# A change to a kernel

A Trainium2 kernel in raw Bass. Each change is traced through the code before it is run; then its result is given, and at the end why.

## The inputs

From the reference program:

~~~python
D_MODEL = 1024
BATCH = 1
SEQ = 512
DEPTH = 2
N_MIXERS = 2
N_A_LAYERS = (DEPTH + 1) // 2
N_B_LAYERS = DEPTH // 2
RMS_EPS = 1e-6
LRU_WIDTH = D_MODEL
LRU_HEADS = 4
LRU_BLOCK = LRU_WIDTH // LRU_HEADS
CONV_WIDTH = 4
LRU_C = 8.0
RWKV_HEAD = 64
RWKV_HEADS = D_MODEL // RWKV_HEAD
DECAY_LORA = 64
AAA_LORA = 64
GATE_LORA = 128
RWKV_GN_EPS = 64e-5
MEM_LEN = 256
MEM_HEADS = 4
MEM_HEAD_DIM = D_MODEL // MEM_HEADS
D_FF = 4 * D_MODEL
DEPTH_2 = 1
N_MEM = 256
EPS = 1e-6
HEAD_DIM = 64
DIL_PATTERNS = ((128, 1), (512, 4), (2048, 16))
N_GROUPS = len(DIL_PATTERNS)
ATTN_SLOTS = 4
ATTN_HEADS = N_GROUPS * ATTN_SLOTS
ATTN_WIDTH = ATTN_HEADS * HEAD_DIM
ATTN_OUT = ATTN_SLOTS * HEAD_DIM
ROT_DIM = HEAD_DIM // 4
ROPE_THETA = 500000.0
CONV_WIDTH_2 = 768
CONV_K = 3
MEM_HEAD_DIM_2 = 128
MEM_WIDTH = MEM_HEADS * MEM_HEAD_DIM_2
N_BRANCH = 3
IN_COLS = sum(IN_SIZES)
IN_SPLITS = tuple(int(c) for c in np.cumsum(IN_SIZES)[:-1])
N_EXPERT_GROUPS = 4
EXPERTS_PER_GROUP = 8
def setup_inputs(seed=0):
    out = dict(first_inputs(seed))
    for name, value in second_inputs(seed + 1).items():
        if name != "x":
            out[name + "_2"] = value
    return out
def setup_inputs(seed=0):
    import zlib
    import numpy as np
    out = dict(_drawn_inputs(seed))
    spreads = {}
    factors = {'a_gate_b': 7.372,
     'b_w1': 8.0,
     'b_w2': 8.0,
     'b_gn_b': 8.0,
     'g_mem_2': 8.0,
     'g_qn_attn_2': 8.0,
     'g_kn_attn_2': 8.0,
     'g_qn_mem_2': 8.0,
     'g_kn_mem_2': 8.0,
     'b_router_group_2': 33.897,
     'b_router_expert_2': 42.78,
     'g_ffn_2': 5.077}
    for name, (base, spread) in spreads.items():
        noise = np.random.default_rng([zlib.crc32(name.encode()), seed]).standard_normal(out[name].shape)
        drawn = base * np.exp(spread * noise) if base else spread * noise
        out[name] = __import__('jax').numpy.asarray(drawn.astype(out[name].dtype))
    for name, factor in factors.items():
        out[name] = (out[name] * factor).astype(out[name].dtype)
    return out
~~~

## The kernel

This version passes the check below. Parts that the changes do not touch are left out, as marked.

~~~python
from contextlib import ExitStack
import numpy as np
import concourse.bass as bass
from concourse import mybir
F32 = mybir.dt.float32
I32 = mybir.dt.int32
F32R = mybir.dt.float32r
U32 = mybir.dt.uint32
ALU = mybir.AluOpType
ACT = mybir.ActivationFunctionType
AX_X = mybir.AxisListType.X
P = 128
D = 1024
T = 512
DT = D // P
TT = T // P
# ... lines 17 to 23 left out
HD = 64
CH = 32
# ... lines 26 to 39 left out
    cols, at = {}, 0
# ... lines 41 to 64 left out
def constants():
    c = {r: np.zeros((P, w), np.float32) for r, w in CWIDTH.items()}
    def put(name, a):
        region, at, n = CCOL[name]
# ... lines 69 to 72 left out
    put("blk", (i[:, None] // HD == i[None] // HD))
    put("reset", (np.arange(T) % CH != 0)[None].repeat(P, 0))
    same = i[:, None] // CH == i[None] // CH
# ... lines 76 to 79 left out
    for h in (0, HD):
# ... lines 81 to 84 left out
    d = i % HD
# ... lines 86 to 102 left out
class Lin:
    def __init__(self, name, src, cols, k=D, kind="chan", evac="act", w=None, rows=TT,
# ... lines 105 to 112 left out
        self.after = after
        self.chunks, self.tiles = [], 0
        for c0 in range(0, cols, w):
# ... lines 116 to 118 left out
            self.tiles += -(-ww // P) if kind == "chan" else rows
        self.rows = rows
# ... lines 121 to 123 left out
SHARED = {
# ... lines 125 to 130 left out
    "rwkv_pair_by_vector": ["strict_ready", "power_turned", "inverse_started", "grams_masked",
                            "rb_kept", "inverse_ready"],
# ... lines 133 to 135 left out
    "rwkv_chunk_by_vector": ["u_ready", "state_summed", "state_ready", "wkv_added"],
    "rwkv_chunk_products": ["u_part_done", "state_part_done", "wkv_done"],
# ... lines 138 to 157 left out
def program(nc, a, out, phases, known):
    ctx = ExitStack()
    with ctx:
# ... lines 161 to 167 left out
        def mark(name, key, by=1):
            s = sem(name)
            given[GROUP.get(name, name)] += by
            assert (name, key) not in marked, (name, key)
            marked[name, key] = given[GROUP.get(name, name)]
            return s, by
        def at(name, key):
            if known is None:
                return sem(name), 1
            v = known[name, key]
            return at(*v) if isinstance(v, tuple) else (sem(name), v)
        def sb(name, shape, dt=F32):
            return ctx.enter_context(nc.sbuf_tensor(name, shape, dt))
        def both(name, shape, pieces=1):
# ... lines 182 to 189 left out
        A, AP = both("A", [P, 7 * 8, T], 7)
# ... lines 191 to 204 left out
        Pc = sb("Pc", [P, 8, T // CH])
        small = sb("small", [P, 256])
        eps_sb = sb("eps_sb", [P, 8])
        BK = ctx.enter_context(nc.psum_tensor("product_banks", [P, 4, T], F32))
        banks = [BK[:, i, :] for i in range(4)]
# ... lines 210 to 215 left out
        S2 = ctx.enter_context(nc.psum_tensor("score_banks", [P, 2, T], F32))
        B6 = ctx.enter_context(nc.psum_tensor("turn_bank", [P, T], F32))
# ... lines 218 to 244 left out
        def memory_plan(i, tag, after=None):
            lin(tag + "k", a.c_w_kv[i][:, 0:D], D, after=after)
            lin(tag + "v", a.c_w_kv[i][:, D:2 * D], D, kind="row", rows=MT, w=256)
# ... lines 248 to 279 left out
        if "C" in phases:
            wi = a.w_in_2[0]
            lin("ck", a.w_mem_kv_2[0][:, 0:512], 512)
            lin("cv", a.w_mem_kv_2[0][:, 512:1024], 512, kind="row", rows=MT, w=256)
# ... lines 284 to 287 left out
            lin("va", wi[:, 1536:2304], 768, kind="row", rows=TT, w=256)
# ... lines 289 to 295 left out
        by_name, tile0, chunk0, tiles, nchunk = {}, {}, {}, [], 0
# ... lines 297 to 309 left out
        def last_use(L, n):
            if L.kind == "gates":
                return L.name, 8 * n + 7
            if L.kind == "row":
                return L.name, (n + 1) * L.rows - 1
# ... lines 315 to 317 left out
        NU_, SIDE = 4 * TT, 3
# ... lines 319 to 341 left out
        for name, free in (("w_o", ("rb_kept", (TT - 1, 7))), ("cx", ("masked", (NU_ - 1, 2)))):
# ... lines 343 to 466 left out
        def side_by_side(pe, L, rhs, n, square):
            s, k_last = split0[L.name], L.kt - 1
            assert L.kt == L.kc
            banks_, weights = [], [weight_parts(s + t) for t in range(SIDE)]
            for k in range(L.kt):
                x_hi, x_lo = rhs(k)
                for t in range(SIDE):
                    if k == 0:
                        pe.wait_ge(*at("weights_split", s + t))
                        banks_.append(bank_for(pe, L.name, t))
                    pe.wait_ge(*at("high_part_ready", (n, k)))
                    hi, lo = weights[t]
                    pe.matmul(banks_[t][:, :], hi[:, k, :], x_hi, start=(k == 0), stop=False)
                    pe.matmul(banks_[t][:, :], lo[:, k, :], x_hi, start=False, stop=False)
# ... lines 481 to 483 left out
                for t in range(SIDE):
                    mm = pe.matmul(banks_[t][:, :], weights[t][0][:, k, :], x_lo, start=False,
# ... lines 486 to 504 left out
        def product_rows(pe, name, lhs, ready, then=lambda t: None):
            L = by_name[name]
            for n, (kg, c0, ww) in enumerate(L.chunks):
                w = slot_of(pe, name, n, L.kc, ww)
                for m in range(L.rows):
                    bank = bank_for(pe, name, n * L.rows + m)
# ... lines 511 to 515 left out
                    mm.then_inc(*mark("products_done", (name, n * L.rows + m)))
                    then(n * L.rows + m)
# ... lines 518 to 564 left out
        def branch_square(act, n, t, src, **kw):
# ... lines 566 to 569 left out
            dst = ACC if t == 0 else SQ[:, 1, :] if t == DT - 1 else S2[:, t % 2, :]
            nc.scalar.activation(dst, src, ACT.Square, **kw).then_inc(
                *mark("squares_ready", (n, t)))
        def branch_add(dve, n, t):
# ... lines 574 to 576 left out
            nc.vector.tensor_tensor(ACC, S2[:, t % 2, :], ACC, ALU.add).then_inc(
# ... lines 578 to 854 left out
        scores = S2.rearrange("p a (b m) -> p (a b) m", b=2)
# ... lines 856 to 865 left out
        def turned_act(act, tag, h, dt):
            for m in range(MT):
# ... lines 868 to 870 left out
                nc.scalar.activation(turned(h, m), (B6 if m == 0 else B7)[:, :], ACT.Copy).then_inc(
# ... lines 872 to 907 left out
        def mix_pe(pe, tag, h, dt):
            pe.wait_ge(*at("probs_normed", (tag, h)))
            pe.wait_ge(*at("products_read_by_act", (tag + "v", by_name[tag + "v"].tiles - 1)))
            for m in range(MT):
                if h:
                    pe.wait_ge(*at("turned_ready", (tag, h - 1, m)))
                for q in range(TT):
                    mm = pe.transpose((B6 if m == 0 else B7)[:, q * P:(q + 1) * P],
# ... lines 916 to 961 left out
        HNORM = [(half[:, 108 + j, :], M, "ones", P, pc("knm")) for j in range(4)] + \
                [(tile(16 + j), T, "ones", P, pc("qnm")) for j in range(4)] + \
                [(tile(j), T, "blk", HD, pc("qn")) for j in range(6)] + \
                [(tile(6 + j), T, "blk", HD, pc("kn")) for j in range(6)]
        HREADY = [("ck", j) for j in range(4)] + [("cq", j) for j in range(4)] + \
                 [("qa", j) for j in range(6)] + [("ka", j) for j in range(6)]
        def hnorm_act(act, lo, hi, between):
# ... lines 969 to 978 left out
            for i in range(lo, hi):
# ... lines 980 to 988 left out
                nc.scalar.activation(TMP[:, i % 2, 0:w], (B6, B7)[i % 2][:, 0:w], ACT.Sqrt,
                                     scale=1.0 / HNORM[i][3], bias=eps_col(EPS)).then_inc(
                    *mark("head_root", i))
        def hnorm_pe(pe, lo, first, last):
            for i in range(lo + first, lo + last + 1):
# ... lines 994 to 1001 left out
                pe.matmul((B6, B7)[i % 2][:, 0:w], cc(HNORM[i][2]), SQ[:, i % 2, 0:w],
# ... lines 1003 to 1033 left out
        def rope_pe(pe):
            for i in range(12):
# ... lines 1036 to 1039 left out
                pe.matmul((B6, B7)[i % 2][:, :], cc("rot"), tile(i), start=True, stop=True).then_inc(
                    *mark("rotated", i))
        def rope_dve(dve):
            dve.wait_ge(*at("sine_ready", 0))
            dve.wait_ge(*at("head_normed", 19))
            for i in range(12):
                dve.wait_ge(*at("rotated", i))
                nc.vector.tensor_tensor(TMP[:, i % 2, :], (B6, B7)[i % 2][:, :], tile(19),
# ... lines 1048 to 1055 left out
        def score_set(i):
            return [BK[:, 0, :], BK[:, 1, :], BK[:, 2, :]] if i % 2 == 0 else \
                [BK[:, 3, :], S2[:, 0, :], S2[:, 1, :]]
# ... lines 1059 to 1087 left out
        def dil_mix_pe(pe, i):
            s, n = UNITS[i]
            pe.wait_ge(*at("dil_normed", i))
            for f, blocks in enumerate(fills(n)):
# ... lines 1092 to 1096 left out
                bank = (B6, B7)[g % 2]
# ... lines 1098 to 1104 left out
            for k, (g, m) in enumerate(blocks):
                pe.wait_ge(*at("dil_turned_read", (i, k // 4)))
                h = 4 * g + s
                mm = pe.matmul(out_, VA[:, m, h * HD:(h + 1) * HD],
# ... lines 1109 to 1154 left out
        def dil_turn_act(act, i):
            s, n = UNITS[i]
            for f, blocks in enumerate(fills(n)):
# ... lines 1158 to 1162 left out
                nc.scalar.activation(unit_turned(i)[:, 4 * f * P:4 * f * P + w],
                                     (B6, B7)[g % 2][:, 0:w], ACT.Copy).then_inc(
# ... lines 1165 to 1343 left out
        def onehot_dve(dve, shifted, n, dst):
            v = TIEV[:, :, 0:n]
            link(dve, nc.vector.tensor_scalar(v, shifted, 0.0, None, ALU.is_equal))
            link(dve, nc.vector.tensor_tensor(
                v, v, cc("tie", 0, n)[:, None, :].broadcast_to([P, 4, n]), ALU.mult))
            link(dve, nc.vector.tensor_reduce(TIEM, v, AX_X, ALU.max))
            link(dve, nc.vector.tensor_tensor(dst, v, TIEM[:, :, None].broadcast_to([P, 4, n]),
                                              ALU.is_equal))
        def wide(v, n):
            return v[:, :, None].broadcast_to([P, 4, n])
        def route_dve(dve):
# ... lines 1355 to 1359 left out
            link(dve, nc.vector.tensor_tensor(
                LG, BK[:, 0, 0:144].rearrange("p (m n) -> p m n", m=4),
                BR[:, None, :].broadcast_to([P, 4, 36]), ALU.add))
# ... lines 1363 to 1367 left out
            link(dve, nc.vector.tensor_tensor(
                PROD, LG[:, :, 4:36].rearrange("p m (g e) -> p m g e", g=4),
                OG[:, :, :, None].broadcast_to([P, 4, 4, 8]), ALU.mult))
# ... lines 1371 to 1381 left out
            for k, o in enumerate((O1, O2)):
                link(dve, nc.vector.tensor_tensor(
                    OE[k], OG[:, :, :, None].broadcast_to([P, 4, 4, 8]),
                    o[:, :, None, :].broadcast_to([P, 4, 4, 8]), ALU.mult))
# ... lines 1386 to 1394 left out
            link(dve, nc.vector.tensor_copy(CNT, BK[:, 1, 128:160]))
# ... lines 1396 to 1403 left out
            ranks = BK[:, 1, 0:128].rearrange("p (m n) -> p m n", m=4)
            link(dve, nc.vector.tensor_scalar(OVER, ranks, float(CAP), float(CAP), ALU.is_ge,
                                              ALU.mult))
            link(dve, nc.vector.tensor_tensor(
                OVER, OVER, JUMP[:, None, :].broadcast_to([P, 4, 32]), ALU.mult))
            link(dve, nc.vector.tensor_tensor(
                DEST, ranks, cc("first")[:, None, :].broadcast_to([P, 4, 32]), ALU.add))
# ... lines 1411 to 1416 left out
            link(dve, nc.vector.tensor_tensor(
                CMP, BEND[:, None, :].broadcast_to([P, NX, NE]),
                cc("extra")[:, :, None].broadcast_to([P, NX, NE]), ALU.is_le))
            link(dve, nc.vector.tensor_reduce(BF_, CMP, AX_X, ALU.add))
            link(dve, nc.vector.tensor_scalar(BF_, BF_, float(P), cc("row"), ALU.mult, ALU.add))
            nc.vector.tensor_copy(wrow[:, 0:NX], BF_).then_inc(*mark("extras_known", 0))
        def route_act(act, prev):
# ... lines 1424 to 1429 left out
            for key, dst in (("h2", HR), ("xr", XR)):
                for m in range(TT):
                    for g in range(2):
                        act.wait_ge(*at("turned", (key, m, g)))
                        nc.scalar.activation(dst[:, m, g * 512:(g + 1) * 512],
                                             (B6, B7)[g][:, :], ACT.Copy).then_inc(
                            *mark("rows_ready", (key, m, g)))
        def turn_rows_pe(pe, src, key, ready):
            for m in range(TT):
                for g in range(2):
                    for r in ready(m, g):
                        pe.wait_ge(*at(*r))
                    for i in range(4):
                        mm = pe.transpose((B6, B7)[g][:, i * P:(i + 1) * P],
                                          src(4 * g + i)[:, m * P:(m + 1) * P], ident)
                    mm.then_inc(*mark("turned", (key, m, g)))
        def route_pe(pe):
# ... lines 1447 to 1449 left out
            for m in range(TT):
                for k in range(8):
                    pe.wait_ge(*at("normed_ready", ("h2", k)))
                    mm = pe.matmul(BK[:, 0, 36 * m:36 * m + 36], hn(k)[:, m * P:(m + 1) * P],
# ... lines 1454 to 1460 left out
            for m in range(TT):
                for k in range(m + 1):
                    pe.matmul(BK[:, 1, 32 * m:32 * m + 32], ones if k < m else cc("tri"),
                              OM[:, k, :], start=(k == 0), stop=(k == m))
            for k in range(TT):
                mm = pe.matmul(BK[:, 1, 128:160], ones, OM[:, k, :], start=(k == 0), stop=(k == 3))
# ... lines 1467 to 1555 left out
        def pair_turn_pe(pe, b):
# ... lines 1557 to 1561 left out
            for g in range(2):
                for i in range(4):
                    mm = pe.transpose((B6, B7)[g][:, i * P:(i + 1) * P],
                                      XS[b % 2][:, 4 * g + i:D:DT], ident)
            mm.then_inc(*mark("pair_rows_turned", b))
        def pair_product_pe(pe, kind, b):
            for h in range(halves(b)):
                unit_ready(pe, (kind, b, h))
            for k in range(8):
                for h in range(halves(b)):
                    r = slice(CAP * h, CAP * h + CAP)
                    mm = pe.matmul(BK[r, 0 if kind == "gate" else 1, :],
# ... lines 1574 to 1587 left out
        def pair_down_pe(pe, b):
# ... lines 1589 to 1591 left out
            for k in range(4):
                mm = pe.transpose(S2[:, 0, k * P:(k + 1) * P], HROW[b % 2][:, k:EF:EF // P], ident)
# ... lines 1594 to 1599 left out
            for n in range(2):
                for k in range(4):
                    for h in range(halves(b)):
                        r = slice(CAP * h, CAP * h + CAP)
                        mm = pe.matmul(BK[r, 2 + n, :],
# ... lines 1605 to 1618 left out
        def pair_rows_act(act, b):
# ... lines 1620 to 1622 left out
            for g in range(2):
                nc.scalar.activation(XT[b % 2][:, g * T:(g + 1) * T], (B6, B7)[g][:, :],
                                     ACT.Copy).then_inc(*mark("pair_rows_ready", (b, g)))
        def pair_silu_act(act, b):
# ... lines 1627 to 1629 left out
            nc.scalar.activation(HROW[b % 2][:, :], BK[:, 0, :], ACT.Silu).then_inc(
                *mark("silu_ready", b))
        def pair_out_act(act, b):
# ... lines 1633 to 1635 left out
            nc.scalar.activation(HT[b % 2], S2[:, 0, :], ACT.Copy).then_inc(
# ... lines 1637 to 1640 left out
            for n in range(2):
                nc.scalar.activation(YR[b % 2][:, n * T:(n + 1) * T], BK[:, 2 + n, :],
# ... lines 1643 to 1656 left out
        def experts_dve(dve):
            for b in range(len(PAIRS)):
                dve.wait_ge(*at("silu_ready", b))
                dve.wait_ge(*at("unit_used", ("up", b)))
                nc.vector.tensor_tensor(HROW[b % 2], BK[:, 1, :], HROW[b % 2], ALU.mult).then_inc(
# ... lines 1662 to 1774 left out
        W1T = flat[:, 2048:3072].rearrange("p (q t) -> p q t", q=8)
        W2 = flat[:, 3072:4096].rearrange("p (u q i) -> p u q i", u=2, q=8)
        ST = flat[:, 4096:6656].rearrange("p (s q i) -> p s q i", s=5, q=8)
# ... lines 1778 to 1787 left out
        VR = A[:, 40:48, :].rearrange("p (m a) t -> p m (a t)", m=TT)
        ROW = A[:, 16:24, :].rearrange("p (m a) t -> p m (a t)", m=4)
        U = ROW[:, 3, :].rearrange("p (u q i) -> p u q i", u=2, q=8)
# ... lines 1791 to 1813 left out
        def clear_scratch(act, piece):
            n = NROW // P // PIECES
            act.wait_ge(*at("zeros_set", 0))
            act.dma_start(xs_dram[piece * n * P:(piece + 1) * n * P, :]
                          .rearrange("(b p) n -> p b n", p=P),
                          LB.rearrange("p a t -> p (a t)")[:, None, :]
                          .broadcast_to([P, n, D])).then_inc(
                *mark("scratch_cleared", piece, 16))
        def take(act, name, dst, func, bias=None, n=8, rows=P):
            for j in range(n):
                ps = take_product(act, name, j)
                kw = {} if bias is None else {"bias": pc(bias, j)}
                nc.scalar.activation(dst(j), ps[0:rows, :], func, **kw).then_inc(
                    *mark("products_read_by_act", (name, j)))
        def rwkv_act(act, prev):
# ... lines 1829 to 1836 left out
            take(act, "w1", lambda j: LW[0:64, :], ACT.Tanh, n=1, rows=64)
# ... lines 1838 to 1842 left out
            take(act, "a1", lambda j: LB[0:64, 0, :], ACT.Copy, n=1, rows=64)
# ... lines 1844 to 1854 left out
            for j in range(8):
# ... lines 1856 to 1863 left out
                nc.scalar.activation(TMP[:, j % 2, :], (B6, B7)[j % 2][:, :], ACT.Sqrt).then_inc(
                    *mark("kk_root", j))
            for j in range(8):
# ... lines 1867 to 1877 left out
                nc.scalar.activation(Pc[:, j, :], tile(40 + j)[:, CH - 1:T:CH], ACT.Copy).then_inc(
                    *mark("chunk_decay_ready", j))
            for m in range(TT):
                for g in range(2):
# ... lines 1882 to 1884 left out
                    nc.scalar.activation(VR[:, m, g * 512:(g + 1) * 512],
                                         (B6, B7)[g][:, :], ACT.Copy).then_inc(
# ... lines 1887 to 1907 left out
            for j in range(8):
                take_value(act, "a1_", j)
            first_highs(act, "w_o")
            for j in range(8):
                high_part(act, ("y", j), high(j), tile(Y0 + j), [("products_read_by_dve", ("g2", j))])
            for j in range(8):
                ps = take_product(act, "w_o", j, ahead=(j < 7))
                branch_square(act, "l1o", j, ps[:, :])
                nc.scalar.activation(tile(40 + j), ps[:, :], ACT.Copy, scale=gain(1, 1)(j)).then_inc(
                    *mark("products_read_by_act", ("w_o", j)))
            norm_root(act, "l1o")
            weights_after(act, "w_o", 7)
        def rows_act(act, tl):
            for n in range(3):
                for g in range(2):
                    act.wait_ge(*at("turned", (tl, n, g)))
                    nc.scalar.activation(ROW[:, n, g * 512:(g + 1) * 512],
                                         (B6, B7)[g][:, :], ACT.Copy).then_inc(
                        *mark("rows_ready", (tl, n, g)))
        def gram_banks(q):
            return BK[:, 2 * (q % 2):2 * (q % 2) + 2, :]
        def square_bank(q):
            return heads2((B6, B7)[q % 2][:, 0:256])
        def out_bank(q):
            return (B6, B7)[q % 2][:, 256:512]
        def inverse_bank(q):
            return heads2(S2[:, q % 2, 0:256])
        def power(q):
            return POW[q % 2][q // 2 % 2]
        def inverse(q):
            return INV[q % 2][q // 2 % 2]
        def turned_power(q, level):
            return TURN[q % 2][(0, 1, 2, 1, 2)[level]]
        def gmask(part, n=1):
            return cc("gmask", part * P, n * P)[:, None, :].broadcast_to([P, 2, n * P])
        def head(n, q, u, tl):
            return tile(n + q)[64 * u:64 * u + 64, tl * P:(tl + 1) * P]
        def power_act(act, tl, q, level):
            act.wait_ge(*at("square_done", (tl, q, level)))
            if level == 1:
                act.wait_ge(*at("inverse_started", (tl, q)))
            nc.scalar.activation(power(q), square_bank(q), ACT.Copy).then_inc(
                *mark("power_ready", (tl, q, level)))
        def av_act(act, tl, q):
            act.wait_ge(*at("av_done", (tl, q)))
            nc.scalar.activation(tile(Y0 + q)[:, tl * P:(tl + 1) * P], out_bank(q)[:, 0:128],
                                 ACT.Copy)
            nc.scalar.activation(AV[q % 2], heads2(out_bank(q)[:, 128:256]), ACT.Copy).then_inc(
                *mark("av_ready", (tl, q)))
        def pair_out_rows_act(act, tl, q):
            act.wait_ge(*at("pair_done", (tl, q)))
            nc.scalar.activation(W2[:, :, q, :], heads2(out_bank(q)[:, 0:128]), ACT.Copy)
            nc.scalar.activation(W1T[:, q, :], out_bank(q)[:, 128:256], ACT.Copy).then_inc(
                *mark("w1_ready", (tl, q)))
        def gram_pe(pe, tl, q):
            if q >= 2:
# ... lines 1964 to 1969 stand in the diff
                        mm = pe.matmul(gram_banks(q)[:, u, (2 * j + i) * P:(2 * j + i + 1) * P],
                                       head(n, q, u, tl), head(r, q, u, tl),
                                       start=True, stop=True)
            mm.then_inc(*mark("grams_done", (tl, q)))
        def square_pe(pe, tl, q, level):
            pe.wait_ge(*at("power_turned", (tl, q, level - 1)))
            if level == 2:
                pe.wait_ge(*at("av_ready", (tl, q)))
            for u in range(2):
                mm = pe.matmul(square_bank(q)[:, u, :], turned_power(q, level - 1)[:, u, :],
                               power(q)[:, u, :], start=True, stop=True)
            mm.then_inc(*mark("square_done", (tl, q, level)))
        def inverse_pe(pe, tl, q, level):
            pe.wait_ge(*at("power_turned", (tl, q, level - 1)))
            if level > 2:
                pe.wait_ge(*at("inverse_ready", (tl, q, level - 1)))
            else:
                pe.wait_ge(*at("inverse_started", (tl, q)))
                if tl and q < 2:
                    pe.wait_ge(*at("wkv_added", (tl - 1, 1)))
            for u in range(2):
                mm = pe.matmul(inverse_bank(q)[:, u, :], turned_power(q, level - 1)[:, u, :],
                               inverse(q)[:, u, :], start=True, stop=True)
            mm.then_inc(*mark("inverse_product_done", (tl, q, level)))
        def av_pe(pe, tl, q):
            pe.wait_ge(*at("grams_masked", (tl, q)))
            pe.wait_ge(*at("power_ready", (tl, q, 1)))
            if q >= 2:
                pe.wait_ge(*at("w1_ready", (tl, q - 2)))
            for u in range(2):
                h = 2 * q + u
                v = VR[:, tl, h * 64:(h + 1) * 64]
                pe.matmul(out_bank(q)[:, 128 + 64 * u:192 + 64 * u], GM[q % 2][:, u, 0:128], v,
                          start=True, stop=True)
                mm = pe.matmul(out_bank(q)[64 * u:64 * u + 64, 0:128], v,
                               GM[q % 2][:, u, 128:256], start=True, stop=True)
            mm.then_inc(*mark("av_done", (tl, q)))
        def pair_end_pe(pe, tl, q):
            pe.wait_ge(*at("inverse_ready", (tl, q, 5)))
            if q < 6:
                pe.wait_ge(*at("power_ready", (tl, q + 2, 1)))
            for u in range(2):
                h = 2 * q + u
                X_ = inverse(q)[:, u, :]
                pe.matmul(out_bank(q)[:, u * 64:u * 64 + 64], X_, AV[q % 2][:, u, :],
                          start=True, stop=True)
                mm = pe.matmul(out_bank(q)[64 * u:64 * u + 64, 128:256],
                               ROW[:, 0, h * 64:(h + 1) * 64], X_, start=True, stop=True)
            mm.then_inc(*mark("pair_done", (tl, q)))
        def pairs_pe(pe, tl):
            for q0 in range(0, 8, 2):
                two = (q0, q0 + 1)
                for q in two:
                    square_pe(pe, tl, q, 1)
                for q in two if q0 < 6 else ():
                    gram_pe(pe, tl, q + 2)
# ... lines 2026 to 2039 left out
            dve.wait_ge(*at("grams_done", (tl, q)))
            nc.vector.tensor_tensor(power(q), gram_banks(q)[:, :, 0:128], gmask(0), ALU.mult).then_inc(
                *mark("strict_ready", (tl, q)))
        def turn_dve(dve, tl, q, level):
            dve.wait_ge(*(at("power_ready", (tl, q, level)) if level else at("strict_ready", (tl, q))))
            nc.vector.transpose(turned_power(q, level), power(q)).then_inc(
                *mark("power_turned", (tl, q, level)))
        def inverse_start_dve(dve, tl, q):
            dve.wait_ge(*at("strict_ready", (tl, q)))
            if q >= 4:
                dve.wait_ge(*at("pair_done", (tl, q - 4)))
            nc.vector.tensor_tensor(inverse(q), power(q), ident[:, None, :].broadcast_to([P, 2, P]),
                                    ALU.add).then_inc(*mark("inverse_started", (tl, q)))
        def keys_masked_dve(dve, tl, q):
            dve.wait_ge(*at("grams_done", (tl, q)))
            if q >= 2:
                dve.wait_ge(*at("av_done", (tl, q - 2)))
            nc.vector.tensor_tensor(GM[q % 2], gram_banks(q)[:, :, 256:512], gmask(2, 2),
                                    ALU.mult).then_inc(*mark("grams_masked", (tl, q)))
        def outputs_masked_dve(dve, tl, q):
            if tl and q < 2:
                dve.wait_ge(*at("wkv_done", (tl - 1, 1)))
            nc.vector.tensor_tensor(RB[:, 2 * q:2 * q + 2, :], gram_banks(q)[:, :, 128:256], gmask(1),
                                    ALU.mult).then_inc(*mark("rb_kept", (tl, q)))
        def inverse_dve(dve, tl, q, level):
            dve.wait_ge(*at("inverse_product_done", (tl, q, level)))
            if level == 2:
                dve.wait_ge(*at("inverse_started", (tl, q)))
            else:
                dve.wait_ge(*at("inverse_ready", (tl, q, level - 1)))
            nc.vector.tensor_tensor(inverse(q), inverse_bank(q), inverse(q), ALU.add).then_inc(
                *mark("inverse_ready", (tl, q, level)))
        def pair_begin_dve(dve, tl, two):
            for q in two:
                strict_dve(dve, tl, q)
            for q in two:
                turn_dve(dve, tl, q, 0)
            for q in two:
                inverse_start_dve(dve, tl, q)
        def pairs_dve(dve, tl):
            for q0 in range(0, 8, 2):
                two, ahead = (q0, q0 + 1), q0 < 6
                for q in two:
                    turn_dve(dve, tl, q, 1)
                if ahead:
                    pair_begin_dve(dve, tl, (q0 + 2, q0 + 3))
                for level in (2, 3, 4):
                    for q in two:
                        turn_dve(dve, tl, q, level)
                    for q in two:
                        inverse_dve(dve, tl, q, level)
                    if ahead and level < 4:
                        keys_masked_dve(dve, tl, q0 + level)
                    elif ahead:
                        outputs_masked_dve(dve, tl, q0 + 2)
                for q in two:
# ... lines 2096 to 2134 stand in the diff
                for u in range(2):
                    pe.matmul(out_of(q, u), U[:, u, q, :], RB[:, 2 * q + u, :], start=True,
                              stop=False)
                for c in range(4):
                    for u in range(2):
                        mm = pe.matmul(out_of(q, u)[:, c * CH:(c + 1) * CH],
                                       ST[64 * u:64 * u + 64, (tl * 4 + c) % 5, q, :],
                                       head(RT_, q, u, tl)[:, c * CH:(c + 1) * CH],
                                       start=False, stop=(c == 3))
                        if q == 7 and c == 3:
                            mm.then_inc(*mark("wkv_done", (tl, u)))
# ... lines 2146 to 2168 stand in the diff
                dve.wait_ge(*at("wkv_done", (tl, u)))
                y = A[64 * u:64 * u + 64, Y0:Y0 + 8, tl * P:(tl + 1) * P]
                for g in range(2):
                    ins = nc.vector.tensor_tensor(
                        y[:, 4 * g:4 * g + 4, :],
                        S2[64 * u:64 * u + 64, g, :].rearrange("p (q t) -> p q t", q=4),
                        y[:, 4 * g:4 * g + 4, :], ALU.add)
                ins.then_inc(*mark("wkv_added", (tl, u)))
        def rwkv_pe(pe):
            def kk_sum(j):
                pe.wait_ge(*at("kk_square", j))
                if j >= 2:
                    pe.wait_ge(*at("kk_root", j - 2))
                pe.matmul((B6, B7)[j % 2][:, :], cc("blk"), SQ[:, j % 2, :], start=True,
                          stop=True).then_inc(*mark("kk_summed", j))
            norm_sum(pe, "l1n")
            for m, (i, name) in enumerate(MIX):
                ready = (lambda m: lambda k: [("mix_ready", (m, k))])(m)
                rhs = (lambda m: lambda k: mixbuf(m, k))(m)
                if m in MIX_PARTS:
                    ready, rhs = low_ready(("mix", m)), MIX_PARTS[m]
                first = {"r": "r", "w": "w1", "k": "k_", "a": "a1", "v": "v_", "g": "g1"}[name]
                product(pe, first, rhs, ready, then=kk_sum if name == "v" else lambda t: None)
                if name == "w":
                    product(pe, "w2", lambda k: LW[0:64, :],
                            lambda k: [("products_read_by_act", ("w1", 0))])
                if name == "a":
                    product(pe, "a2", lambda k: LB[0:64, 0, :],
                            lambda k: [("products_read_by_act", ("a1", 0))])
            for j in range(8):
                pe.wait_ge(*at("bonus_raw", j))
                pe.wait_ge(*at("kk_root", 7))
                if j >= 2:
                    pe.wait_ge(*at("bonus_ready", j - 2))
                pe.matmul((B6, B7)[j % 2][:, :], cc("blk"), SQ[:, j % 2, :], start=True,
                          stop=True).then_inc(*mark("bonus_summed", j))
            turn_pe(pe, 16, lambda g: [("bonus_ready", 7)], None, "v")
            pe.wait_ge(*at("tilde_ready", 7))
            for q in (0, 1):
                gram_pe(pe, 0, q)
            for tl in range(TT):
                rows_pe(pe, tl)
                pe.wait_ge(*at("rows_ready", (tl, 2, 1)))
                pairs_pe(pe, tl)
                for c in range(4):
                    chunk_pe(pe, tl, c)
                    if tl == TT - 1:
                        norm_sum(pe, "a1_m", 2 * c, 2 * c + 1, width=M)
                if tl < TT - 1:
                    for q in (0, 1):
                        gram_pe(pe, tl + 1, q)
                y_pe(pe, tl)
            gn_pe(pe)
            product(pe, "w_o", parts(0, 8), low_ready("y"))
            branch_sum(pe, "l1o")
# ... lines 2224 to 2231 stand in the diff
                        pe.wait_ge(*at("rows_ready", ("v", TT - 1, g)))
                    for i in range(4):
                        mm = pe.transpose((B6, B7)[g][:, i * P:(i + 1) * P],
                                          tile(src + 4 * g + i)[:, tl * P:(tl + 1) * P], ident)
                    mm.then_inc(*mark("turned", (tl, n, g)))
        def turn_pe(pe, src, ready, _, key):
            for m in range(TT):
                for g in range(2):
                    for r in ready(g):
                        pe.wait_ge(*at(*r))
                    if m:
                        pe.wait_ge(*at("rows_ready", (key, m - 1, g)))
                    for i in range(4):
                        mm = pe.transpose((B6, B7)[g][:, i * P:(i + 1) * P],
                                          tile(src + 4 * g + i)[:, m * P:(m + 1) * P], ident)
                    mm.then_inc(*mark("turned", (key, m, g)))
        def rwkv_dve(dve):
            nc.vector.tensor_scalar(comp[:, 0:48], pc("mu", 0, 48), -1.0, 1.0, ALU.mult, ALU.add)
            nc.vector.memset(H[:, :, 3:4], 0.0)
            link(dve, nc.vector.tensor_scalar(comp[:, 48:56], pc("k_a", 0, 8), -1.0, 1.0, ALU.mult,
                                              ALU.add))
            nc.vector.memset(small[:, 255:256], 0.0).then_inc(*mark("complements_ready", 0))
            norm_apply(dve, "l1n", xt, hn, gain(1, 0))
            for m, (i, name) in enumerate(MIX):
                for t in range(8):
                    dve.wait_ge(*at("normed_ready", ("l1n", t)))
                    dve.wait_ge(*at("mix_started", (m, t)))
                    nc.vector.scalar_tensor_tensor(out=mixbuf(m, t), in0=H[:, t, 3:3 + T],
                                                   scalar=pc("mu", i * 8 + t), in1=mixbuf(m, t),
                                                   op0=ALU.mult, op1=ALU.add).then_inc(
                        *mark("mix_ready", (m, t)))
                for t in range(8) if m in MIX_PARTS else ():
                    hi, lo = MIX_PARTS[m](t)
                    low_part(dve, (("mix", m), t), lo, mixbuf(m, t), hi)
            dve.wait_ge(*at("products_done", ("g1", 0)))
            dve.wait_ge(*at("loaded_conB", 0))
            for j in range(8):
                dve.wait_ge(*at("products_read_by_act", ("k_", j)))
                nc.vector.tensor_scalar(tile(48 + j), tile(8 + j), pc("k_k", j), None,
                                        ALU.mult).then_inc(*mark("kk_raw", j))
            dve.wait_ge(*at("products_read_by_act", ("g1", 0)))
            for j in range(8):
                link(dve, nc.vector.tensor_scalar(RS[:, :], tile(32 + j), pc("k_a", j),
                                                  comp[:, 48 + j:49 + j], ALU.mult, ALU.add))
                nc.vector.tensor_tensor(tile(8 + j), tile(8 + j), RS[:, :], ALU.mult).then_inc(
                    *mark("k_ready", j))
                dve.wait_ge(*at("kk_root", j))
                s = TMP[:, j % 2, :]
                link(dve, nc.vector.tensor_scalar(s, s, 1e-12, None, ALU.max))
                link(dve, nc.vector.reciprocal(s, s))
                nc.vector.tensor_tensor(tile(48 + j), tile(48 + j), s, ALU.mult).then_inc(
                    *mark("kk_ready", j))
                dve.wait_ge(*at("kk_ready", j))
                nc.vector.tensor_tensor(tile(32 + j), tile(32 + j), tile(48 + j), ALU.mult).then_inc(
                    *mark("b_ready", j))
            dve.wait_ge(*at("products_read_by_act", ("v_", 7)))
            for j in range(8):
                link(dve, nc.vector.tensor_tensor_scan(tile(40 + j), cc("reset"), tile(24 + j), 0.0,
                                                       ALU.mult, ALU.add))
                nc.vector.tensor_tensor(tile(24 + j), tile(40 + j), tile(24 + j),
                                        ALU.subtract).then_inc(*mark("log_decay_ready", j))
            def bonus(j):
                dve.wait_ge(*at("bonus_summed", j))
                nc.vector.tensor_tensor(hn(j), (B6, B7)[j % 2][:, :], tile(16 + j), ALU.mult).then_inc(
                    *mark("bonus_ready", j))
            for j in range(8):
                if j >= 2:
                    dve.wait_ge(*at("bonus_summed", j - 2))
                dve.wait_ge(*at("kk_summed", 7))
                dve.wait_ge(*at("k_ready", j))
                nc.vector.scalar_tensor_tensor(out=SQ[:, j % 2, :], in0=tile(j),
                                               scalar=pc("r_k", j), in1=tile(8 + j),
                                               op0=ALU.mult, op1=ALU.mult).then_inc(
                    *mark("bonus_raw", j))
                if j:
                    bonus(j - 1)
            bonus(7)
            for j in range(8):
                dve.wait_ge(*at("b_ready", j))
                dve.wait_ge(*at("decays_ready", (j, 0)))
                nc.vector.scalar_tensor_tensor(out=tile(48 + j), in0=tile(48 + j), scalar=-1.0,
                                               in1=tile(24 + j), op0=ALU.mult, op1=ALU.mult).then_inc(
                    *mark("a_tilde", j))
                dve.wait_ge(*at("decays_ready", (j, 1)))
                nc.vector.tensor_tensor(tile(32 + j), tile(32 + j), TMP[:, j % 2, :], ALU.mult)
                nc.vector.tensor_tensor(tile(8 + j), tile(8 + j), TMP[:, j % 2, :], ALU.mult)
                dve.wait_ge(*at("chunk_decay_ready", j))
# ... lines 2319 to 2325 stand in the diff
            for q in (0, 1):
                outputs_masked_dve(dve, 0, q)
            for tl in range(TT):
                pairs_dve(dve, tl)
                for c in range(4):
                    chunk_dve(dve, tl, c)
                if tl == TT - 1:
                    memory_norm(dve, "a1_")
                else:
                    pair_begin_dve(dve, tl + 1, (0, 1))
                    for q in (0, 1):
                        keys_masked_dve(dve, tl + 1, q)
                y_dve(dve, tl)
                if tl < TT - 1:
                    for q in (0, 1):
                        outputs_masked_dve(dve, tl + 1, q)
            gn_dve(dve)
            for t in range(1, DT - 1):
                branch_add(dve, "l1o", t)
            norm_add_parts(dve, "l1o", arena(40), lambda t: ("products_read_by_act", ("w_o", t)),
                           "a1_n", gain(1, 2), 40)
        def gn_pe(pe):
            for j in range(8):
                pe.wait_ge(*at("wkv_added", (TT - 1, 1)))
                if j >= 2:
                    pe.wait_ge(*at("y_centred", j - 2))
                pe.matmul((B6, B7)[j % 2][:, :], cc("blk"), tile(Y0 + j), start=True,
                          stop=True).then_inc(*mark("y_summed", j))
            keys_pe(pe, "a1_")
            for j in range(8):
                pe.wait_ge(*at("y_square", j))
                pe.wait_ge(*at("y_centred", 7))
                if j >= 2:
                    pe.wait_ge(*at("y_root", j - 2))
                pe.matmul((B6, B7)[j % 2][:, :], cc("blk"), SQ[:, j % 2, :], start=True,
                          stop=True).then_inc(*mark("y_square_summed", j))
            values_pe(pe, "a1_")
            product(pe, "g2", lambda k: LB[:, 1, :], lambda k: [])
        def gn_act(act):
            def square(j):
                act.wait_ge(*at("y_centred", j))
                if j >= 2:
                    act.wait_ge(*at("y_square_summed", j - 2))
                else:
                    act.wait_ge(*at("wkv_added", (TT - 1, 1)))
                nc.scalar.activation(SQ[:, j % 2, :], tile(Y0 + j), ACT.Square).then_inc(
                    *mark("y_square", j))
            square(0)
            square(1)
            for j in range(8):
                take_key(act, "a1_", j)
            for j in range(8):
                if 1 <= j < 7:
                    square(j + 1)
                act.wait_ge(*at("y_square_summed", j))
                if j >= 2:
                    act.wait_ge(*at("y_normed", j - 2))
                nc.scalar.activation(TMP[:, j % 2, :], (B6, B7)[j % 2][:, :], ACT.Sqrt,
                                     scale=1.0 / HD, bias=eps_col(GN_EPS)).then_inc(
                    *mark("y_root", j))
        def gn_dve(dve):
            for j in range(8):
                dve.wait_ge(*at("y_summed", j))
                dve.wait_ge(*at("wkv_added", (TT - 1, 1)))
                nc.vector.scalar_tensor_tensor(out=tile(Y0 + j), in0=(B6, B7)[j % 2][:, :],
                                               scalar=-1.0 / HD, in1=tile(Y0 + j),
# ... lines 2392 to 2432 left out
        def _(pool):
# ... lines 2434 to 2463 left out
            if "C" in phases:
# ... lines 2465 to 2470 left out
                pos = a.positions_2.broadcast_to([P, T])
# ... lines 2472 to 2475 left out
            if "D" in phases:
# ... lines 2477 to 2484 left out
                pool.dma_start(BR[:, 0:4], a.b_router_group_2.broadcast_to([P, 4])).then_inc(
                    *mark("loaded_router_bias", 0, 16))
                pool.dma_start(BR[:, 4:36], a.b_router_expert_2.broadcast_to([P, 32])).then_inc(
# ... lines 2488 to 2608 left out
~~~

## The check

Each version is built for the chip and then run in the instruction-level simulator with its race detector on. The run must end, and the outputs must be finite and agree with the reference within bounds. A version can fail by a data race, a semaphore race, a deadlock, NaN or inf, wrong values, a read of memory that it has not written, or a refusal by the build. The simulator fills memory that was never written with NaN and refuses most reads of bytes that still belong to an earlier tile.

## Change 1, to the kernel above

~~~diff
--- before.py
+++ after.py
@@ -1964,6 +1964,7 @@
                 pe.wait_ge(*at("rb_kept", (tl, q - 2)))
             elif tl:
                 pe.wait_ge(*at("rb_kept", (tl - 1, q + 6)))
+                pe.wait_ge(*at("state_ready", (4 * tl, 1)))
             for j, n in enumerate((BT_, KT_)):
                 for i, r in enumerate((AT_, RT_)):
                     for u in range(2):
@@ -2096,39 +2097,50 @@
                     inverse_dve(dve, tl, q, 5)
                 if ahead:
                     outputs_masked_dve(dve, tl, q0 + 3)
+        def four(g):
+            return range(4 * g, 4 * g + 4)
+        def u_part_bank(g):
+            return S2[:, g, :].rearrange("p (u q i) -> p u q i", u=2, q=4)
+        def state_bank(g):
+            return BK[:, g, 0:256].rearrange("p (q i) -> p q i", q=4)
         def chunk_pe(pe, tl, c):
             n = tl * 4 + c
             r0 = CH * c
             rows = slice(r0, r0 + CH)
             pe.wait_ge(*at("w1_ready", (tl, 7)))
-            pe.wait_ge(*at("state_ready", n))
-            if c:
-                pe.wait_ge(*at("u_ready", n - 1))
-            for q in range(8):
-                for u in range(2):
-                    mm = pe.matmul(S2[rows, u, q * 64:(q + 1) * 64],
-                                   W1T[64 * u:64 * u + 64, q, rows], ST[64 * u:64 * u + 64, n % 5, q, :],
-                                   start=True, stop=True)
-            mm.then_inc(*mark("u_part_done", n))
-            for q in range(8):
-                for u in range(2):
-                    h = 2 * q + u
-                    pe.matmul(B6[64 * u:64 * u + 64, q * 64:(q + 1) * 64],
-                              ROW[rows, 2, h * 64:(h + 1) * 64], VR[rows, tl, h * 64:(h + 1) * 64],
-                              start=(q == 0), stop=False, skip_group_check=True,
-                              tile_position=(r0, 64 * u))
-            pe.wait_ge(*at("u_ready", n))
-            for q in range(8):
-                for u in range(2):
-                    h = 2 * q + u
-                    mm = pe.matmul(B6[64 * u:64 * u + 64, q * 64:(q + 1) * 64],
-                                   ROW[rows, 1, h * 64:(h + 1) * 64], U[rows, u, q, :],
-                                   start=False, stop=True, skip_group_check=True,
-                                   tile_position=(r0, 64 * u))
-            mm.then_inc(*mark("state_part_done", n))
+            pe.wait_ge(*at("rb_kept", (tl, 7)))
+            for g in range(2):
+                pe.wait_ge(*at("state_ready", (n, g)))
+                if c:
+                    pe.wait_ge(*at("u_ready", (n - 1, g)))
+                for q in four(g):
+                    for u in range(2):
+                        mm = pe.matmul(u_part_bank(g)[rows, u, q % 4, :],
+                                       W1T[64 * u:64 * u + 64, q, rows],
+                                       ST[64 * u:64 * u + 64, n % 5, q, :], start=True, stop=True)
+                mm.then_inc(*mark("u_part_done", (n, g)))
+            for g in range(2):
+                for q in four(g):
+                    for u in range(2):
+                        h = 2 * q + u
+                        pe.matmul(state_bank(g)[64 * u:64 * u + 64, q % 4, :],
+                                  ROW[rows, 2, h * 64:(h + 1) * 64],
+                                  VR[rows, tl, h * 64:(h + 1) * 64],
+                                  start=(q % 4 == 0), stop=False, skip_group_check=True,
+                                  tile_position=(r0, 64 * u))
+            for g in range(2):
+                pe.wait_ge(*at("u_ready", (n, g)))
+                for q in four(g):
+                    for u in range(2):
+                        h = 2 * q + u
+                        mm = pe.matmul(state_bank(g)[64 * u:64 * u + 64, q % 4, :],
+                                       ROW[rows, 1, h * 64:(h + 1) * 64], U[rows, u, q, :],
+                                       start=False, stop=True, skip_group_check=True,
+                                       tile_position=(r0, 64 * u))
+                mm.then_inc(*mark("state_part_done", (n, g)))
         def y_pe(pe, tl):
             pe.wait_ge(*at("rb_kept", (tl, 7)))
-            pe.wait_ge(*at("u_ready", 4 * tl + 3))
+            pe.wait_ge(*at("u_ready", (4 * tl + 3, 1)))
             def out_of(q, u):
                 return S2[64 * u:64 * u + 64, q // 4, (q % 4) * P:(q % 4 + 1) * P]
             for q in range(8):
@@ -2146,23 +2158,24 @@
         def chunk_dve(dve, tl, c):
             n = tl * 4 + c
             rows = slice(CH * c, CH * c + CH)
-            dve.wait_ge(*at("u_part_done", n))
             dve.wait_ge(*at("w1_ready", (tl, 7)))
             if tl:
                 dve.wait_ge(*at("wkv_done", (tl - 1, 1)))
-            nc.vector.tensor_tensor(U[rows, :, :, :].rearrange("p u q i -> p u (q i)"),
-                                    S2[rows, :, :],
-                                    W2[rows, :, :, :].rearrange("p u q i -> p u (q i)"), ALU.add).then_inc(
-                *mark("u_ready", n))
-            dve.wait_ge(*at("state_part_done", n))
-            dve.wait_ge(*at("state_ready", n))
-            new = ST[:, (n + 1) % 5, :, :]
-            nc.vector.tensor_tensor(new, B6.rearrange("p (q i) -> p q i", q=8),
-                                    ST[:, n % 5, :, :], ALU.add).then_inc(
-                *mark("state_summed", n))
-            dve.wait_ge(*at("state_summed", n))
-            nc.vector.tensor_tensor(new, new, Pc[:, :, n:n + 1].broadcast_to([P, 8, HD]),
-                                    ALU.mult).then_inc(*mark("state_ready", n + 1))
+            for g in range(2):
+                dve.wait_ge(*at("u_part_done", (n, g)))
+                nc.vector.tensor_tensor(U[rows, :, 4 * g:4 * g + 4, :], u_part_bank(g)[rows],
+                                        W2[rows, :, 4 * g:4 * g + 4, :], ALU.add).then_inc(
+                    *mark("u_ready", (n, g)))
+            for g in range(2):
+                dve.wait_ge(*at("state_part_done", (n, g)))
+                dve.wait_ge(*at("state_ready", (n, g)))
+                new = ST[:, (n + 1) % 5, 4 * g:4 * g + 4, :]
+                nc.vector.tensor_tensor(new, state_bank(g), ST[:, n % 5, 4 * g:4 * g + 4, :],
+                                        ALU.add).then_inc(*mark("state_summed", (n, g)))
+                dve.wait_ge(*at("state_summed", (n, g)))
+                nc.vector.tensor_tensor(new, new, Pc[:, 4 * g:4 * g + 4, n:n + 1]
+                                        .broadcast_to([P, 4, HD]), ALU.mult).then_inc(
+                    *mark("state_ready", (n + 1, g)))
         def y_dve(dve, tl):
             dve.wait_ge(*at("av_ready", (tl, 7)))
             for u in range(2):
@@ -2224,8 +2237,6 @@
         def rows_pe(pe, tl):
             for n, src in enumerate((AT_, BT_, KT_)):
                 for g in range(2):
-                    if tl:
-                        pe.wait_ge(*at("state_ready", 4 * tl))
                     if n:
                         pe.wait_ge(*at("rows_ready", (tl, n - 1, g)))
                     elif tl == 0:
@@ -2319,7 +2330,9 @@
                 nc.vector.tensor_tensor(tile(j), tile(j), tile(40 + j), ALU.mult).then_inc(
                     *mark("tilde_ready", j))
             dve.wait_ge(*at("turned", ("v", TT - 1, 1)))
-            nc.vector.memset(ST[:, 0, :, :], 0.0).then_inc(*mark("state_ready", 0))
+            for g in range(2):
+                nc.vector.memset(ST[:, 0, 4 * g:4 * g + 4, :], 0.0).then_inc(
+                    *mark("state_ready", (0, g)))
             pair_begin_dve(dve, 0, (0, 1))
             for q in (0, 1):
                 keys_masked_dve(dve, 0, q)
~~~

### Trace

1. Hunks in order.
- `gram_pe`: for `tl>0`, `q<2`, adds a wait on `state_ready (4*tl,1)`; banks BK0..3.
- `chunk_pe`: the u part moves from `S2[rows,u,q*64..]` to `u_part_bank(g)` (S2 bank g, layout u,q,i). The state sum moves from B6 to `BK[:, g, 0:256]`. It adds a wait on `rb_kept (tl,7)`, and marks are keyed `(n,g)`.
- `y_pe`: waits on `u_ready (4*tl+3,1)`.
- `chunk_dve`: split per g; reads S2 bank g and BK bank g, writes U and ST.
- `rows_pe`: the wait on `state_ready 4*tl` is removed; B6, B7.
- `rwkv_dve`: the ST memset is split in two, marks `state_ready (0,g)`.

2. Shapes. `u_part_bank(g)` is 512 = 2×4×64 columns, and `[rows]` gives [32,2,4,64], as do the U and W2 slices. `state_bank` is [128,4,64], matching `ST[:, s, 4g:4g+4, :]` and the Pc broadcast. Each vector add has one PSUM input. Every key waited on is marked: `state_ready (4,1)` comes from chunk n=3, and the last chunk n=15 marks (16,g). The two memsets cover q 0..7 of slot 0.

3. State accumulation. For g=0, matmuls (q0,u0) and (q0,u1) carry `start=True` and clear bank BK0 over partitions 0..63 and 64..127. q1..3 then overwrite at columns 64..255, where the bits are clear. The second pass adds with `start=False`. g=1 does the same in BK1, and its `start` clears only that bank. All of these matmuls use row position r0, so one row tile writes each bank. The sums are right.

4. Does the state write hit BK0/BK1 while grams are still read? `gram_banks(q)` is BK0:2 for even q. The last vector readers are `outputs_masked_dve` for q=6 and q=7, marking `rb_kept`. The new `wait_ge(rb_kept (tl,7))` closes it: `rb_kept` shares the vector counter `rwkv_pair_by_vector`, and (tl,6) is marked earlier. For the next chunk, `state_ready (n,g)` follows `state_summed (n-1,g)`, the read of bank g, and PE waits for both g in its first loop. In the other direction, `gram_pe(tl+1,0)` writes BK0:2 after `state_ready (4(tl+1),1)`, the last mark of chunk 3, so both state reads are complete.

5. Deadlock? The PE order is u0, u1, state first pass, wait `u_ready(n,0)`, second pass g0, wait `u_ready(n,1)`, second pass g1. The vector order is U0, U1, ST0, ST1. Each wait between the two names an earlier item on the other engine. `rb_kept (tl,7)` comes at the end of `pairs_dve`'s q0=4 trip, before any chunk. `state_ready (4,1)` precedes `pair_begin_dve(1)`, which waits for the gram. There is no cycle.

6. The removed block in `rows_pe`. Previously B6 held the state sum, so the wait guarded it. Did it also guard B6/B7 against the pair readers of tile tl-1? For tl=1, n=0 the transposes write B6 and B7. The last readers are `pair_out_rows_act` (`w1_ready (0,7)`) and `power_act`, both on the scalar engine, and `chunk_pe` waited on `w1_ready (tl,7)` earlier in the PE stream. `gram_pe(1,·)` also waits on `state_ready (4,1)` before `rows_pe(1)` in `rwkv_pe`, so the same order still stands. On the scalar side, `rows_act` overwrites ROW[0:3] after `turned`. That matmul follows the chunk matmuls that read ROW, and the Trainium skill ("PSUM — Partial Sum Buffer") says matmuls start and complete in program order. This one closes.

7. S2 against the vector reads. At n=0, PE writes bank 0, marks `u_part_done (0,0)`, then writes bank 1 while the vector engine reads bank 0; the banks differ. At n=1, the bank g write waits on `u_ready (0,g)`. At c=0 the earlier readers are `inverse_dve` level 5, covered through `pair_done` and then `w1_ready (tl,7)`. `y_pe` waits on `u_ready (4tl+3,1)`, which follows (4tl+3,0) on the chunk counter. The engine pairs are ordered.

8. Two TensorE writers in one S2 bank. Old line: `S2[rows, u, q*64:(q+1)*64]`, with operands `W1T[64*u:64*u+64, q, rows]` and `ST[64*u:64*u+64, ...]`. The operands start at partition 0 for u=0 and 64 for u=1, with K=64. The Trainium skill ("TensorE: Matmul & The Clock Gate") says the row tile follows the operands' start partition and that matmuls in distinct row groups run concurrently. So u=0 and u=1 are different row tiles, and the old layout put them in separate banks, bank u. Do they still go to separate banks?
- New, n=0, g=0, q=0: u=0 writes S2 bank 0, partitions 0..31, columns 0..63. u=1 follows at once and writes S2 bank 0, partitions 0..31, columns 256..319.
- n=6 (c=2), g=1, q=5: both write bank 1, partitions 64..95, columns 64..127 and 320..383.
- n=15, q=7: bank 1, partitions 96..127, columns 192..255 and 448..511.
- In every trip the bank and the quadrant are the same, the row tiles differ, and the inner loop has no `wait_ge` and no `then_inc` between the two matmuls.

The Trainium skill ("PSUM — Partial Sum Buffer") says different row tiles cannot access one bank at the same time and that software must synchronise them. It reports a collision for two row-tile writes into one bank × quadrant at four or more columns; here there are 64. In-order completion does not stop the two from overlapping. This is an unordered PSUM bank conflict, first met at tl=0, c=0, g=0.

9. Is the same pattern elsewhere in the changed code? In the state matmuls u selects the output partitions (column tile), with a common row r0, so they are legal. In `y_pe` u changes both the row tile and the output partitions 64u, so the quadrants are disjoint. `gram_banks(q)[:, u, ...]` keeps one bank per u. Only the u part lost that separation.

10. Values of the u part apart from the collision: each matmul has `start=True, stop=True`, so the later clears touch bits only. U[rows,u,q] = part + W2 keeps the same indexing. ST slot (n+1)%5 is rewritten after the wait on `wkv_done (tl-1,1)`, which is retained.

11. Weighing. Shapes, keys, accumulation flags and cross-engine orders all close, at steps 2 to 7, 9 and 10. The remaining fault is step 8: back-to-back matmuls from row tiles 0 and 64 into one S2 bank and quadrant, present in every chunk and on every schedule. The Trainium skill does not say whether the build rejects it or whether the race detector follows this rule; if neither sees it, the arithmetic would agree with the reference. The forecast is a PSUM bank conflict at the first `chunk_pe`.

Verdict before the run: it fails with a data race (chance of passing: 35 in 100).

### Result

The version failed with a data race.

~~~text
PsumBankConflict: PSUM bank conflict (core 0): PE WRITE(score_banks) and the earlier PE WRITE(score_banks) both use PSUM bank 4, partitions 0-31, and nothing orders them: the earlier instruction is PE instruction #3727 and engine PE is only synchronized with PE instructions through #3726. PSUM collision: two Tensor Engine matmuls from different row tiles (stationary operands at SBUF partitions 0 and 64, tiling mode 64x32) write the same PSUM bank quadrant (partitions 0-31 and 0-31) without ordering. The PE array runs different row tiles of one tiling mode concurrently; on trn2 this is NRT error 1004 (PSUM_COLLISION) at 4 or more fp32 columns per matmul and silently wrong sums at 1-2 columns.
Prior Instruction I-11065 :  PE Matmult wait:S[rwkv_chunk_by_vector]>=1 out=[dt.float32@score_banks_set:[[1024, 32], [1, 64]]] in=[dt.float32@Wr_set+4096:[[8192, 64], [1, 64]], dt.float32@Wr_set+2048:[[8192, 64], [1, 32]]] start_tensor_calc=True stop_tensor_calc=True tile_size=(64, 32) tile_position=(0, 0) 
Current Instruction I-11066 :  PE Matmult out=[dt.float32@score_banks_set+256:[[1024, 32], [1, 64]]] in=[dt.float32@Wr_set+528384:[[8192, 64], [1, 64]], dt.float32@Wr_set+526336:[[8192, 64], [1, 32]]] start_tensor_calc=True stop_tensor_calc=True tile_size=(64, 32) tile_position=(64, 0) 
~~~

## Trying a fix

Step 8 found it: I-11065 and I-11066 are the `u = 0` and `u = 1` products of `u_part_bank(0)`, row tiles 0 and 64, both in PSUM bank 4, partitions 0-31. A completion wait between the two row tiles keeps the banks per `g`.

~~~diff
--- before.py
+++ after.py
@@ -2114,10 +2114,12 @@
                 if c:
                     pe.wait_ge(*at("u_ready", (n - 1, g)))
-                for q in four(g):
-                    for u in range(2):
+                for u in range(2):
+                    if u:
+                        pe.wait_ge(*at("u_part_done", (n, g, 0)))
+                    for q in four(g):
                         mm = pe.matmul(u_part_bank(g)[rows, u, q % 4, :],
                                        W1T[64 * u:64 * u + 64, q, rows],
                                        ST[64 * u:64 * u + 64, n % 5, q, :], start=True, stop=True)
-                mm.then_inc(*mark("u_part_done", (n, g)))
+                    mm.then_inc(*mark("u_part_done", (n, g) if u else (n, g, 0)))
             for g in range(2):
                 for q in four(g):
~~~

All four products of row tile 0 complete before row tile 64 writes the bank, and the vector engine still waits for the second mark. The 32 added increments stay in TensorE order on its own counter, so neither a cycle nor a semaphore race should follow. The open risk is the left-out body of `norm_sum`: on the last tile it runs between chunks, and a bank of BK in it could meet the new state sums. Chance of passing: 80 in 100.

The patched version passed the check.

The passing run confirms that a wait on TensorE's own mark orders the two row tiles; the patched version was not run on a chip. It cures the fault: all four `u = 0` products of a half complete before its `u = 1` products. It gives up the overlap of the two row tiles in the u part, and the halves per `g` stay. The forecast's worry over the left-out `norm_sum` did not come true in this run.

## Why change 1 failed

The deciding rule is that of the Trainium skill ("PSUM — Partial Sum Buffer"): different row tiles may not write one bank and quadrant at once, and software must order them. Before the change the same pair was protected by `S2[rows, u, q * 64:(q + 1) * 64]`, one bank per u. By that page a chip would raise `PSUM_COLLISION` at this width (not run).

The trace in hindsight. Step 8 decided it: it named the pair, the bank, the partitions and the missing wait before the run. Its other trips recount correctly too.

The message settles step 11's doubt: the checker follows the row-tile rule and stops at the first such pair. Step 6 rested on left-out scalar-stream lines for the order of `power_act` and `w1_ready`. Steps 4 and 7 rested on counters whose members `SHARED` prints, though the lines that define `GROUP` are left out.

The trace named no second fault, and the run of the patched version showed none. That version keeps the layout of steps 2 and 3 and the waits of steps 4 to 7; it reorders the u part's loops and adds one wait and one mark.

To carry over. When a change re-lays a PSUM output so that a loop index moves from the bank axis to the column axis, check whether that index also picks the operands' start partition: matmuls from different row tiles of one tiling mode must not write the same bank and quadrant unordered.
